# A change to a kernel

A Trainium2 kernel in raw Bass. Each change is traced through the code before it is run; then its result is given, and at the end why.

## The inputs

From the reference program:

~~~python
D_MODEL = 1024
BATCH = 1
SEQ = 256
DEPTH = 2
N_MIXERS = 4
GROUP_WIDTH = D_MODEL // N_MIXERS
HEADS = 4
HEAD_DIM = GROUP_WIDTH // HEADS
CONV_WIDTH = 3
SGU_CHUNK = 128
GLA_KEY_DIM = HEAD_DIM // 2
GLA_GATE_RANK = 16
GLA_GATE_NORMALIZER = 16.0
LA_CHUNK = 16
D_FF = 2816
N_EXPERTS = 8
TOP_K = 2
D_FF_EXPERT = 3584
N_MOD = 6
N_DENSE_LAYERS = (DEPTH + 1) // 2
N_MOE_LAYERS = DEPTH // 2
EPS = 1e-6
PROJ_SIZES = (
    GROUP_WIDTH, GROUP_WIDTH, GROUP_WIDTH,
    GROUP_WIDTH, GROUP_WIDTH,
    HEADS * GLA_KEY_DIM, HEADS * GLA_KEY_DIM, GROUP_WIDTH,
    GLA_GATE_RANK, GROUP_WIDTH,
    GROUP_WIDTH, GROUP_WIDTH, GROUP_WIDTH, GROUP_WIDTH,
)
IN_PROJ_WIDTH = sum(PROJ_SIZES)
N_HEADS = 16
HEAD_DIM_2 = D_MODEL // N_HEADS
HD = N_HEADS * HEAD_DIM_2
ROT_DIM = HEAD_DIM_2 // 4
ROPE_THETA = 500000.0
Q_BLOCK = 128
N_KV_GROUPS = 2
HEADS_PER_GROUP = N_HEADS // N_KV_GROUPS
CMP_LEN = 32
CMP_STRIDE = 16
CMP_HIDDEN = 256
SLC_LEN = 64
SLC_TOPK = 16
WIN = 512
def setup_inputs(seed=0):
    out = dict(first_inputs(seed))
    for name, value in second_inputs(seed + 1).items():
        if name != "x":
            out[name + "_2"] = value
    return out
def setup_inputs(seed=0):
    import zlib
    import numpy as np
    out = dict(_drawn_inputs(seed))
    spreads = {}
    factors = {'norm_ffn_g': 3.015,
     'sgu_norm_g': 8.0,
     'sgu_b': 8.0,
     'gla_b_gate': 5.515,
     'gla_norm_g': 7.513,
     'hgrn_lower_bounds': 3.35,
     'hgrn_norm_g': 8.0,
     'a_norm_2': 4.768,
     'a_b_f_2': 2.891,
     'a_q_gain_2': 8.0,
     'a_k_gain_2': 7.142,
     'kv_norm_2': 8.0,
     'kc_pe_2': 22.148,
     'vc_pe_2': 63.003,
     'kc_gain_2': 8.0,
     'ks_gain_2': 8.0,
     'kw_gain_2': 8.0,
     'b_norm_2': 8.0,
     'b_b_gate_2': 46.884,
     'b_q_gain_2': 8.0,
     'f_norm_2': 2.698,
     'f_conv_b_2': 5.654}
    for name, (base, spread) in spreads.items():
        noise = np.random.default_rng([zlib.crc32(name.encode()), seed]).standard_normal(out[name].shape)
        drawn = base * np.exp(spread * noise) if base else spread * noise
        out[name] = jnp.asarray(drawn.astype(out[name].dtype))
    for name, factor in factors.items():
        out[name] = (out[name] * factor).astype(out[name].dtype)
    return out
~~~

## The kernel

This version passes the check below. Parts that the changes do not touch are left out, as marked.

~~~python
from contextlib import ExitStack
import numpy as np
import concourse.bass as bass
from concourse import mybir
F32 = mybir.dt.float32
I32 = mybir.dt.int32
ALU = mybir.AluOpType
ACT = mybir.ActivationFunctionType
AX = mybir.AxisListType.X
P = 128
T = 256
NT = T // P
D = 1024
KD = D // P
# ... lines 15 to 17 left out
SETW = 3072
NSLOT = 7
# ... lines 20 to 22 left out
N_EXP = 8
# ... lines 24 to 27 left out
NH = 16
AUG = HD + 2
GRP = 2
# ... lines 31 to 39 left out
def _columns():
    at, out = 0, {}
# ... lines 42 to 52 left out
def _rows():
    at, out = 0, {}
    for name, n in [("og", 2 * 512), ("qk_g", 2 * HD), ("kc_g", HD), ("ks_g", HD), ("kw_g", HD),
                    ("bq_g", HD), ("b_bg", 48), ("inv", 8)]:
        out[name] = (at, n)
        at += n
    return out, at
ROW, NROW = _rows()
ADA_SETS = 2 * KD
IN_SETS = 8
# ... lines 63 to 68 stand in the diff
CMP_SETS = 3
BQ_SETS = 3
# ... lines 71 to 77 stand in the diff
def head_at(h):
    return (0, h, 32) if h < 4 else (1 + (h - 4) // 2, (h - 4) % 2, HD)
class Track:
    def __init__(self, eng, sems, own):
        self.e, self.sems, self.own = eng, sems, own
        self.made, self.seen = {}, {}
        self.units = 0
        self.full = 0
    def wait(self, event, n=1):
        self.seen[event] = self.seen.get(event, 0) + n
        self.e.wait_ge(self.sems(event), self.seen[event])
    def count_on(self, ins, event):
        self.made[event] = self.made.get(event, 0) + 1
        ins.then_inc(self.sems(event), 1)
    def done(self, ins, event=None):
        event = event or self.own
        self.count_on(ins, event)
        self.e.wait_ge(self.sems(event), self.made[event])
def program(nc, ins, out, upto=99):
    ctx = ExitStack()
    with ctx:
        def sb(name, shape, dt=F32):
            return ctx.enter_context(nc.sbuf_tensor(name, shape, dt))
        sem_of = {}
        def sems(name):
            if name not in sem_of:
                sem_of[name] = ctx.enter_context(nc.semaphore(name))
            return sem_of[name]
        ring = sb("ring", [P, NSLOT, SETW])
        x = sb("x", [P, NT, D])
        h_t = sb("h_t", [P, 2 * NH * AUG])[:, :]
        ym_t = sb("ym_t", [P, 2 * NH * AUG])[:, :]
        h_aug, y_aug = h_t, ym_t
        h_t = h_t[:, 0:KD * T].rearrange("p (k t) -> p k t", k=KD)
        ym_t = ym_t[:, 0:KD * T].rearrange("p (k t) -> p k t", k=KD)
        yacc_b = sb("yacc", [P, NT * D])[:, :]
        yacc = yacc_b.rearrange("p (a d) -> p a d", a=NT)
        proj = sb("proj", [P, 6144])[:, :]
        gate = sb("gate", [P, 2, D])
        scr = sb("scr", [P, 9400])[:, :]
# ... lines 118 to 121 left out
        ident = sb("ident", [P, P])
        cneg = sb("cneg", [P, P])
# ... lines 124 to 136 left out
        def stat(n, dt=F32):
            at_st[0] += n
            v = st[:, at_st[0] - n:at_st[0]]
            return v if dt == F32 else v.bitcast(dt)
        ssq, ms, rt, rstd = (stat(64) for _ in range(4))
        csil = stat(KD)
        amod = [stat(KD) for _ in range(2)]
        bmod = [stat(KD) for _ in range(2)]
        lb, oml = stat(2), stat(2)
        lbt = stat(8)
        comb = stat(NT * N_EXP).rearrange("p (a e) -> p a e", a=NT)
        lg = stat(NT * N_EXP)
        top8 = stat(NT * 8)
        idx8 = stat(NT * 8, mybir.dt.uint32)
        idxf = stat(NT * 8)
        gap2 = stat(NT * 2)
        nmx = stat(12).rearrange("p (b n) -> p b n", b=3)
        sms = stat(12).rearrange("p (b n) -> p b n", b=3)
        rgs = stat(12).rearrange("p (b n) -> p b n", b=3)
        bnst, mv = stat(12), stat(4)
        ones1 = stat(1)
        posi, posf = stat(3, I32), stat(3)
        pev = stat(1)
        assert at_st[0] <= 512
        ones = sb("ones", [P, P])
        iota8 = sb("iota8", [P, N_EXP])
        pf = proj[:, 0:FMB * T].rearrange("p (b t) -> p b t", b=FMB)
        pt = proj[:, FMB * T:FMB * T + NT * TMW].rearrange("p (a n) -> p a n", a=NT)
        adac = proj[:, 0:SETW]
        o8 = proj[:, 0:1024].rearrange("p (a n) -> p a n", a=NT)
        vm = proj[:, 1024:2048].rearrange("p (a n) -> p a n", a=2)
        QBDN = 3 * NCH * P
        qbd = scr[:, 0:QBDN + P]
# ... lines 170 to 175 left out
        zc = yacc_b[:, 0:512].rearrange("p (b t) -> p b t", b=2)
        oc = yacc_b[:, 512:1024].rearrange("p (b t) -> p b t", b=2)
        gl = yacc_b[0:16, 1600:1856]
        sgb = proj[:, 0:1024].rearrange("p (j t) -> p j t", j=4)
# ... lines 180 to 185 stand in the diff
        o_tok = yacc
        pb = [qkv[:, 0, i * 512:(i + 1) * 512] for i in range(3)]
        ptb = [qkv[:, 1, i * 512:(i + 1) * 512] for i in range(3)]
        kvt = scr[:, 4096:5120].rearrange("p (a n) -> p a n", a=NT)
        kk_t = scr[0:HD, 5120:6144].rearrange("p (b g t) -> p b g t", b=2, g=GRP)
        xr = scr[:, 6144:7168].rearrange("p (b g t) -> p b g t", b=2, g=GRP)
        hid, hid2 = (scr[:, 7168 + 120 * i:7288 + 120 * i] for i in range(2))
# ... lines 193 to 203 left out
        bank = [ctx.enter_context(nc.psum_tensor(f"bank{i}", [P, 512], F32)) for i in range(8)]
        def slot(n):
            return ring[:, n % NSLOT, :]
        def landed(e, n, it=0, k=0):
            v = 16 * (n // NSLOT + 1)
            e.wait_ge(sems(f"landed{n % NSLOT}"), v + it if k else v)
        block = ctx.enter_context(nc.Block())
        at = {}
# ... lines 212 to 223 left out
        def _(sp):
# ... lines 225 to 227 left out
            for j in range(NSLOT):
                sp.dma_start(ring[:, j, :], w[j]).then_inc(sems(f"landed{j}"), 16)
            turns = last // NSLOT - 1
            with sp.Fori(0, turns) as i:
                for j in range(NSLOT):
                    sp.wait_ge(sems(f"free{j}"), i + 1)
                    sp.dma_start(ring[:, j, :], w[bass.ds((i + 1) * NSLOT + j, 1)].rearrange("a p n -> (a p) n")
                                 ).then_inc(sems(f"landed{j}"), 16)
            for j in range(last - NSLOT * (turns + 1)):
                sp.wait_ge(sems(f"free{j}"), turns + 1)
                sp.dma_start(ring[:, j, :], w[NSLOT * (turns + 1) + j]).then_inc(sems(f"landed{j}"), 16)
# ... lines 239 to 242 left out
        def _(pool):
# ... lines 244 to 268 left out
            for e in range(N_EXP):
                g.done(pool.memset(iota8[:, e:e + 1], float(e)))
            g.done(pool.memset(ones1, 1.0))
            g.done(pool.memset(sct[:, :, :], 0.0))
            g.count_on(pool.memset(qbd, 0.0), "consts")
            for l in range(DEPTH if upto >= 3 else 1):
# ... lines 275 to 280 stand in the diff
            mm = nc.tensor.matmul
            def take():
                if g.units >= 4:
                    pe.wait_ge(sems("evacuated"), g.units - 3)
                g.units += 1
                return bank[(g.units - 1) % 4]
            def filled(ins):
                ins.then_inc(sems("filled"), 1)
            def release(ins, n):
                ins.then_inc(sems(f"free{n % NSLOT}"), 1)
            def all_out():
                pe.wait_ge(sems("evacuated"), g.units)
            def to_features(src, tiles=KD):
                for u in range(tiles // 2):
                    b = take()
                    for k in range(2):
                        for t in range(NT):
# ... lines 298 to 306 stand in the diff
                    pe.wait_ge(sems(f"free{n % NSLOT}"), n // NSLOT + 1)
                    b = take()
                    for j in range(2 * KD):
                        last = mm(b[:, j:j + 1], adac[:, j * P:(j + 1) * P], ones[:, 0:1], start=True, stop=True)
                    filled(last)
                    for hh in range(2):
                        b = take()
# ... lines 314 to 326 left out
            def mixers(l):
# ... lines 328 to 371 left out
                for t in range(NT):
                    for blk in range(3):
                        b = take()
                        hs, kd = heads(blk)
# ... lines 376 to 427 left out
            def ffn_group(n0, s0, g0, nsteps, dn, ds_, dg):
                def hidden(j):
                    n = n0 + j
                    pe.wait_ge(sems(f"landed{n % NSLOT}"), 16 * (n // NSLOT + 1) + 16 * dn)
                    if not (isinstance(ds_, int) and s0 + j + ds_ < 3):
                        pe.wait_ge(sems("act_ready"), s0 + j - 2 + ds_)
                    b = bank[j % 4]
                    w = slot(n)[:, 0:2 * KD * P].rearrange("p (u k f) -> p u k f", u=2, k=KD)
                    for u in range(2):
                        for k in range(KD):
                            last = mm(b[:, u * T:(u + 1) * T], w[:, u, k, :], h_t[:, k, :],
                                      start=(k == 0), stop=(k == KD - 1))
                    last.then_inc(sems("hidden_full"), 1)
                def output(j):
                    n = n0 + j
                    pe.wait_ge(sems("act_ready"), s0 + j + 1 + ds_)
                    if j == 0 and not (isinstance(dg, int) and g0 + dg == 0):
                        pe.wait_ge(sems("y_out"), 4 * (g0 + dg))
                    for t in range(NT):
                        for hh in range(2):
                            last = mm(bank[4 + 2 * t + hh][:, :], actb[:, j % 4, t * P:(t + 1) * P],
                                      slot(n)[:, 2 * KD * P + hh * 512:2 * KD * P + (hh + 1) * 512],
                                      start=(j == 0), stop=(j == nsteps - 1))
                    release(last, n)
                for j in range(nsteps):
                    hidden(j)
                    if j:
                        output(j - 1)
                output(nsteps - 1)
            def ffn(n0, s0, g0):
# ... lines 458 to 461 left out
                k = NSLOT * DENSE_GROUPS
                ffn_group(n0 + k, s0 + k, g0 + DENSE_GROUPS, DENSE_SETS - k, 0, 0, 0)
            def moe(n0):
                all_out()
                for t in range(NT):
                    b = take()
                    for k in range(KD):
# ... lines 469 to 478 stand in the diff
                        scores(i)
                    if 1 <= i <= units:
                        turn(i - 1)
                    if i >= 2:
                        values(i - 2)
            def forgetting():
# ... lines 485 to 512 left out
                def scores(i):
# ... lines 514 to 517 left out
                    L = P * (t + 1)
# ... lines 519 to 544 left out
            def shared_kv():
# ... lines 546 to 562 left out
                for which in range(2):
                    for m in range(2):
                        b = take()
                        for part in range(2):
                            for i in range(16):
# ... lines 568 to 571 left out
                                wt = slot(n)[:, (tile % 12) * 256 + m * P:(tile % 12) * 256 + (m + 1) * P]
# ... lines 573 to 605 left out
            def sparse():
# ... lines 607 to 628 left out
                def scores(i):
                    t, h = i // NH, i % NH
                    gg = h // (NH // GRP)
                    L = P * (t + 1)
# ... lines 633 to 636 left out
                    for kind in range(2):
                        if t:
                            mm(b[:, kind * T:kind * T + t * P], qh, kk_t[:, kind, gg, 0:t * P], start=True, stop=True)
                        dg = slice(kind * T + t * P, kind * T + L)
# ... lines 641 to 675 left out
            for l in range(DEPTH):
                if upto < (3 if l else 1):
                    break
                ada(l)
                norm_t()
                mixers(l)
# ... lines 682 to 688 stand in the diff
                    moe(at["ffn", 1])
            if upto >= 5:
                norm_t()
                forgetting()
                out_product(at["aout"])
                norm_t()
# ... lines 695 to 706 left out
        def _(dve):
            g = Track(dve, sems, "dve_step")
            v = nc.vector
            def full():
                g.full += 1
                g.units += 1
                dve.wait_ge(sems("filled"), g.full)
                return bank[(g.units - 1) % 4]
            def full_by_set(n):
                g.units += 1
                dve.wait_ge(sems(f"free{n % NSLOT}"), n // NSLOT + 1)
                return bank[(g.units - 1) % 4]
            def out_of(ins):
                g.done(ins, "evacuated")
            def rstd_of(p, n, scale):
                g.done(v.tensor_scalar(ms[0:p, 0:n], ssq[0:p, 0:n], scale, EPS, ALU.mult, ALU.add), "ms_ready")
                g.wait("rt_ready")
                g.done(v.reciprocal(rstd[0:p, 0:n], rt[0:p, 0:n]))
# ... lines 725 to 734 stand in the diff
                    for k in range(2):
                        f = 2 * u + k
                        src = bk[:, k * T:(k + 1) * T]
                        if b is None:
                            i = v.tensor_scalar(h_t[:, f, :], src, a[:, f:f + 1], None, ALU.mult)
                        else:
                            i = v.tensor_scalar(h_t[:, f, :], src, a[:, f:f + 1], b[:, f:f + 1], ALU.mult, ALU.add)
                        if k:
                            out_of(i)
                        else:
                            g.done(i)
# ... lines 746 to 749 left out
            def ada(l):
                for half in range(2):
                    for k in range(KD):
# ... lines 753 to 760 left out
                        i.then_inc(sems(f"free{n % NSLOT}"), 1)
                        dve.wait_ge(sems(f"free{n % NSLOT}"), n // NSLOT + 1)
                    bk = full()
# ... lines 764 to 774 left out
            def mixers(l):
                for s in range(IN_SETS):
                    n = at["in", l] + s
                    for blk in range(3):
                        fb = 3 * s + blk
                        if fb < FMB:
                            bk = full_by_set(n) if blk == 2 else full()
                            out_of(v.tensor_copy(pf[:, fb, :], bk[:, 0:T]))
                    if 3 * s + 2 >= FMB:
                        w, lo = (P, 0) if s == 4 else (COLS, P + (s - 5) * COLS)
                        for t in range(NT):
                            bk = full_by_set(n) if t == NT - 1 else full()
# ... lines 787 to 811 left out
                bk = full()
# ... lines 813 to 849 left out
                for t in range(NT):
                    for blk in range(3):
                        hs, kd = heads(blk)
# ... lines 853 to 862 left out
                        bk = bank[g.units % 4]
# ... lines 864 to 900 left out
            def out_product(n0, gated):
                n = n0 + OUT_SETS - 1
                dve.wait_ge(sems(f"free{n % NSLOT}"), n // NSLOT + 1)
                for t in range(NT):
                    for hh in range(2):
                        hs = slice(hh * 512, (hh + 1) * 512)
                        src = bank[4 + 2 * t + hh][:, :]
                        if gated:
                            g.done(v.tensor_tensor(yacc[:, t, hs], src, gate[:, 0, hs], ALU.mult))
                            src = yacc[:, t, hs]
                        g.done(v.tensor_tensor(x[:, t, hs], x[:, t, hs], src, ALU.add),
                               "x_ready" if t == NT - 1 and hh == 1 else None)
            def ffn_group(n0, s0, g0, nsteps, dn, ds_, dg, conv=None, cf=None):
                turn = 0 if isinstance(ds_, int) else dg
                for j in range(nsteps):
                    n = n0 + j
                    if conv is not None:
                        dve.wait_ge(sems("pre_g"), conv + j + 1 + ds_)
                        bk = bank[j % 4]
                        for tap in (1, 0):
                            d = 2 - tap
                            if tap == 0:
                                dve.wait_ge(sems("tap1"), 2 * (conv + j + 1 + ds_))
                            for u, buf in ((0, cgb), (1, cvb)):
                                wk = cols[:, bass.ds(cf(tap, u, j), 1)]
                                v.scalar_tensor_tensor(
                                    out=buf[:, j % 4, d:T], in0=bk[:, u * T:(u + 1) * T - d], scalar=wk,
                                    in1=buf[:, j % 4, d:T], op0=ALU.mult, op1=ALU.add
                                ).then_inc(sems("tap1" if tap else ("cg_ready", "cv_ready")[u]), 1)
                        dve.wait_ge(sems("cv_ready"), conv + j + 1 + ds_)
                    dve.wait_ge(sems("sg_ready"), s0 + j + 1 + ds_)
                    if not (isinstance(ds_, int) and s0 + j + ds_ < 3):
                        m = n - 3
                        dve.wait_ge(sems(f"free{m % NSLOT}"), m // NSLOT + 1 + turn)
                    second = bank[j % 4][:, T:2 * T] if conv is None else cvb[:, j % 4, :]
                    v.tensor_tensor(actb[:, j % 4, :], second, sgb[:, j % 4, :], ALU.mult
# ... lines 937 to 954 stand in the diff
                if gated:
                    for t in range(NT):
                        g.done(v.tensor_tensor(yacc[:, t, :], yacc[:, t, :], gate[:, 1, :], ALU.mult))
                g.done(v.tensor_tensor(x[:, :, :], x[:, :, :], yacc, ALU.add), last_event)
            def ffn(n0, s0, g0, conv=None, l=0, gated=False, last_event="x_ready"):
                g.done(v.memset(yacc_b, 0.0))
                def cf(tap, u, j, i=0):
# ... lines 962 to 972 left out
            def moe(n0):
# ... lines 974 to 976 left out
                for t in range(NT):
                    ts_ = slice(t * N_EXP, (t + 1) * N_EXP)
                    g.done(v.max(top8[:, ts_], lg[:, ts_]))
                    g.done(v.max_index(idx8[:, ts_], top8[:, ts_], lg[:, ts_]))
                g.done(v.tensor_copy(idxf, idx8))
                for t in range(NT):
                    g.done(v.tensor_tensor(gap2[:, t:t + 1], top8[:, 8 * t + 1:8 * t + 2], top8[:, 8 * t:8 * t + 1],
                                           ALU.subtract), "gap_ready" if t else None)
                g.wait("expgap_ready")
# ... lines 986 to 1003 stand in the diff
                g.done(v.tensor_tensor(dst, dst, gain[0:p, :].unsqueeze(1).to_broadcast([p, heads_, HD]), ALU.mult))
            def forgetting():
                for s in range(IN_SETS):
                    n = at["ain"] + s
                    for t in range(NT):
                        bk = full_by_set(n) if t == NT - 1 else full()
# ... lines 1010 to 1016 left out
                bk = full()
# ... lines 1018 to 1030 left out
                for t in range(NT):
                    for which, dst in ((0, hv), (1, yv)):
                        src = qkv[:, t, which * D:(which + 1) * D].rearrange("p (h v) -> p h v", v=HD)
# ... lines 1034 to 1040 left out
                for i in range(NT * NH + 2):
# ... lines 1042 to 1046 left out
                    if 1 <= i <= NT * NH:
                        k = i - 1
                        L = P * (k // NH + 1)
# ... lines 1050 to 1085 left out
            def shared_kv():
                n = at["kv"]
                for which in range(2):
                    bk = full()
                    src = bk[0:HD, :].rearrange("p (g t) -> p g t", g=GRP)
                    g.done(v.tensor_copy(xr[0:HD, which, :, :], src))
                    out_of(v.tensor_copy(xr[HD:P, which, :, 0:T - 1], src[:, :, 1:T]))
                for t in range(NT):
                    bk = full_by_set(n) if t else full()
                    out_of(v.tensor_copy(kvt[:, t, 0:P], bk[:, 0:P]))
                for t in range(NT):
                    bk = full_by_set(n + 1) if t else full()
                    out_of(v.tensor_copy(kvt[:, t, P:P + COLS], bk[:, 0:COLS]))
                for which in range(2):
                    for m in range(2):
                        if which == 1 and m == 1:
                            bk = full_by_set(at["cmp"] + CMP_SETS - 1)
# ... lines 1103 to 1140 left out
            def sparse():
                for s in range(BQ_SETS):
                    n = at["bq"] + s
                    w = COLS if s < 2 else 256
                    for t in range(NT):
                        bk = full_by_set(n) if t else full()
# ... lines 1147 to 1165 left out
                for i in range(NT * NH + 2):
                    if i < NT * NH:
# ... lines 1168 to 1170 left out
                        L = P * (t + 1)
# ... lines 1172 to 1177 left out
                    if 1 <= i <= NT * NH:
                        k = i - 1
                        L = P * (k // NH + 1)
# ... lines 1181 to 1183 left out
                    if i >= 2:
# ... lines 1185 to 1190 left out
                        bk = full()
# ... lines 1192 to 1224 left out
            for l in range(DEPTH):
# ... lines 1226 to 1228 left out
                    g.wait("csil_ready")
                ada(l)
                norm(amod[0], bmod[0])
                mixers(l)
# ... lines 1233 to 1239 stand in the diff
                    moe(at["ffn", 1])
            if upto >= 4:
                norm_stats()
                dve.wait_ge(sems("ld_final"), 16)
                for t in range(NT):
                    g.done(v.tensor_scalar(x[:, t, :], x[:, t, :], rstd[:, t:t + 1], None, ALU.mult))
# ... lines 1246 to 1257 left out
                g.done(v.tensor_copy(pev, ones1), "x_ready")
# ... lines 1259 to 1267 left out
        def _(act):
# ... lines 1269 to 1273 left out
            def norm(wait=True):
                if wait:
                    g.wait("x_ready")
                for t in range(NT):
                    g.done(a(yacc[:, t, :], x[:, t, :], ACT.Square, accum_out=ssq[:, t:t + 1]),
                           "ssq_ready" if t == NT - 1 else None)
                root(P, NT)
            def mixers(l):
# ... lines 1282 to 1291 left out
                g.done(a(ks, bmid, ACT.Exp, scale=-1.0), "exp_ready")
                g.wait("bl_ready")
                g.done(a(la, la, ACT.Exp))
                g.done(a(dec, bsum.rearrange("p b (c i) -> p b c i", i=CH)[:, :, :, CH - 1], ACT.Exp))
# ... lines 1296 to 1308 stand in the diff
                                  bias=cols[:, bass.ds(cb(u, j), 1)], scale=cols[:, bass.ds(cf(2, u, j), 1)])
# ... lines 1310 to 1316 stand in the diff
                def cb(u, j, i=0):
                    return COL["f_cb"][0] + l * 44 + 22 * u + j + i
                ffn_group(s0, NSLOT, 0, conv, cf, cb)
                with act.Fori(1, DENSE_GROUPS) as i:
                    ffn_group(s0, NSLOT, NSLOT * i, conv, lambda p, q, r: cf(p, q, r, NSLOT * i),
                              lambda q, r: cb(q, r, NSLOT * i))
# ... lines 1323 to 1325 left out
            act.dma_start(x[:, :, :], ins["x"].rearrange("b (a p) d -> p (b a) d", p=P)).then_inc(sems("ld_x"), 16)
            act.dma_start(cols[:, :], ins["cols"]).then_inc(sems("ld_cols"), 16)
            act.dma_start(rows[:, :], ins["rows"]).then_inc(sems("ld_rows"), 16)
            act.dma_start(posi, ins["pos"]).then_inc(sems("ld_pos"), 16)
            def load_layer(l):
# ... lines 1331 to 1333 left out
                act.dma_start(ws[:, :, :], ins["sgu_w"][l]).then_inc(sems(f"ld_ws{l}"), 16)
                act.dma_start(bs[:, :, :], ins["sgu_b"][l]).then_inc(sems(f"ld_ws{l}"), 16)
# ... lines 1336 to 1341 left out
            for l in range(DEPTH):
                if upto < (3 if l else 1):
                    break
                if l:
                    g.wait("x_ready")
                    load_layer(l)
                norm(wait=False)
# ... lines 1349 to 1351 left out
                g.wait("x_ready")
                if l:
                    act.dma_start(gate[:, 0, :], ins["final_g"].to_broadcast([P, D])).then_inc(sems("ld_final"), 16)
                norm(wait=False)
                if l == 0:
                    ffn(FFN_AT[0][0])
                else:
# ... lines 1359 to 1365 stand in the diff
                norm()
                g.wait("z_ready")
                g.done(a(fa, fz, ACT.Abs))
# ... lines 1369 to 1371 left out
                for i in range(NT * NH):
                    L = P * (i // NH + 1)
# ... lines 1374 to 1386 left out
            if upto >= 7:
# ... lines 1388 to 1391 left out
                for i in range(NT * NH):
                    L = P * (i // NH + 1)
# ... lines 1394 to 1469 left out
    for name, src in (("mix_g", "norm_mix_g"), ("ffn_g", "norm_ffn_g"), ("b_ada", "b_ada"), ("conv_w", "conv_w"),
                      ("sgu_g", "sgu_norm_g"), ("gla_bg", "gla_b_gate"), ("hgrn_lb", "hgrn_lower_bounds"),
                      ("a_norm", "a_norm_2"), ("kv_norm", "kv_norm_2"), ("b_norm", "b_norm_2"),
                      ("f_norm", "f_norm_2"), ("f_cw", "f_conv_w_2"), ("f_cb", "f_conv_b_2")):
# ... lines 1474 to 1522 left out
    ins = {k: nc.dram_tensor(f"in_{k}", a.shape, mybir.dt.from_np(a.dtype), kind="ExternalInput").ap()
           for k, a in arrays.items()}
# ... lines 1525 to 1528 left out
~~~

## The check

Each version is built for the chip and then run in the instruction-level simulator with its race detector on. The run must end, and the outputs must be finite and agree with the reference within bounds. A version can fail by a data race, a semaphore race, a deadlock, NaN or inf, wrong values, a read of memory that it has not written, or a refusal by the build. The simulator fills memory that was never written with NaN and refuses most reads of bytes that still belong to an earlier tile.

## Change 1, to the kernel above

~~~diff
--- before.py
+++ after.py
@@ -63,6 +63,7 @@
 OUT_SETS = 3
 DENSE_SETS = F_DENSE // P
 EXP_SETS = F_EXPERT // P
+CAP = P
 DENSE_GROUPS = DENSE_SETS // NSLOT
 QG = EXP_SETS // NSLOT
 KV_SETS = 2
@@ -71,7 +72,7 @@
 N_SETS = (DEPTH * (ADA_SETS + IN_SETS + OUT_SETS) + DENSE_SETS + N_EXP * EXP_SETS
           + IN_SETS + OUT_SETS + DENSE_SETS + KV_SETS + CMP_SETS + BQ_SETS + OUT_SETS + DENSE_SETS)
 FFN_AT = [(0, 0), (DENSE_SETS, DENSE_GROUPS + 1)]
-FFN_AT.append((FFN_AT[1][0] + N_EXP * EXP_SETS, FFN_AT[1][1] + N_EXP * QG))
+FFN_AT.append((FFN_AT[1][0] + N_EXP * EXP_SETS, FFN_AT[1][1]))
 FFN_AT.append((FFN_AT[2][0] + DENSE_SETS, FFN_AT[2][1] + DENSE_GROUPS + 1))
 def heads(blk):
     return ([0, 1, 2, 3], 32) if blk == 0 else ([2 + 2 * blk, 3 + 2 * blk], HD)
@@ -180,6 +181,19 @@
         actb = proj[:, 1024:2048].rearrange("p (j t) -> p j t", j=4)
         cgb = proj[:, 2048:3072].rearrange("p (j t) -> p j t", j=4)
         cvb = proj[:, 3072:4096].rearrange("p (j t) -> p j t", j=4)
+        xn_moe = proj[:, 4096:6144].rearrange("p (a d) -> p a d", a=NT)
+        hg = scr[:, 0:KD * CAP].rearrange("p (k s) -> p k s", k=KD)
+        pick, wpick = (scr[:, 1024 + 256 * i:1280 + 256 * i].rearrange("p (a s) -> p a s", a=NT) for i in range(2))
+        spread = scr[:, 1536:1792]
+        yg = scr[:, 1792:2816]
+        iota_s = scr[:, 2816:2944]
+        place, sel, combx, late = (scr[:, 2944 + 18 * i:2962 + 18 * i].rearrange("p (a e) -> p a e", a=NT)
+                                   for i in range(4))
+        onehot = scr[:, 3016:3024]
+        most, many = scr[:, 3024:3025], scr[:, 3025:3026].bitcast(I32)
+        counts = scr[:, 3026:3034]
+        late_w = scr[:, 4096:4096 + SETW]
+        before = scr[:, 7168:7296]
         qkv = proj.rearrange("p (a n) -> p a n", a=NT)
         q_t = scr[0:AUG, 0:4096].rearrange("p (h t) -> p h t", h=NH)
         k_t = scr[0:AUG, 4096:8192].rearrange("p (h t) -> p h t", h=NH)
@@ -275,6 +289,14 @@
                 pool.wait_ge(sems(f"ld_ws{l}"), 32)
                 g.count_on(pool.affine_select(out=ws[:, :, :], in_=ws[:, :, :], compare_op=ALU.is_ge, fill=0.0,
                                             base=0, pattern=[[0, 4], [1, P]], channel_multiplier=-1), "ws_ready")
+            if upto >= 4:
+                g.wait("many_ready")
+                with pool.If(pool.value_load(many[0:1, :], min_val=0, max_val=1)):
+                    with pool.Fori(0, N_EXP * EXP_SETS) as i:
+                        pool.wait_ge(sems("late_free"), i)
+                        pool.dma_start(late_w, ins["stream"][bass.ds(i + at["ffn", 1], 1)]
+                                       .rearrange("a p n -> (a p) n")).then_inc(sems("late_landed"), 16)
+                pool.nop()
         @block.tensor
         def _(pe):
             g = Track(pe, sems, "pe_step")
@@ -298,9 +320,9 @@
                             last = nc.tensor.transpose(b[:, (2 * k + t) * P:(2 * k + t + 1) * P],
                                                        src(t, 2 * u + k), ident[:, :])
                     filled(last)
-            def norm_t():
+            def norm_t(xn=yacc):
                 g.wait("xn_ready")
-                to_features(lambda t, k: yacc[:, t, k * P:(k + 1) * P])
+                to_features(lambda t, k: xn[:, t, k * P:(k + 1) * P])
             def ada(l):
                 for half in range(2):
                     n = at["ada", l] + KD * half + KD - 1
@@ -469,10 +491,95 @@
                         last = mm(b[:, 0:N_EXP], h_t[:, k, t * P:(t + 1) * P], col("router", k * N_EXP, N_EXP),
                                   start=(k == 0), stop=(k == KD - 1))
                     filled(last)
+                g.wait("sel_ready")
+                b = take()
+                mm(b[:, 0:8], before[:, :], sel[:, 0, 0:N_EXP], start=True, stop=True)
+                mm(b[:, 8:16], before[:, :], sel[:, 1, 0:N_EXP], start=True, stop=False)
+                mm(b[:, 8:16], ones[:, :], sel[:, 0, 0:N_EXP], start=False, stop=True)
+                for t in range(NT):
+                    mm(b[:, 16:24], ones[:, :], sel[:, t, 0:N_EXP], start=(t == 0), stop=(t == 1))
+                filled(mm(b[:, 128:256], ones[:, :], before[:, :], start=True, stop=True))
+                def gather(e1):
+                    for u in (1, 0):
+                        if u == 0 and not isinstance(e1, int):
+                            pe.wait_ge(sems("spread_out"), e1)
+                        if u == 1 and not isinstance(e1, int):
+                            pe.wait_ge(sems("scatter_out"), 2 * (e1 - 1))
+                        for k in range(4):
+                            for t in range(NT):
+                                f = 4 * u + k
+                                last = mm(bank[6 + u][:, k * CAP:(k + 1) * CAP], xn_moe[:, t, f * P:(f + 1) * P],
+                                          pick[:, t, :], start=(t == 0), stop=(t == 1))
+                        last.then_inc(sems("gather_full"), 1)
+                def group(n0, q):
+                    s0 = FFN_AT[1][0]
+                    def hidden(j):
+                        n = n0 + j
+                        pe.wait_ge(sems(f"landed{n % NSLOT}"), 16 * (n // NSLOT + 1) + 16 * q)
+                        pe.wait_ge(sems("act_ready"), s0 + j - 2 + NSLOT * q)
+                        b = bank[j % 4]
+                        w = slot(n)[:, 0:2 * KD * P].rearrange("p (u k f) -> p u k f", u=2, k=KD)
+                        for u in range(2):
+                            for k in range(KD):
+                                last = mm(b[:, u * CAP:(u + 1) * CAP], w[:, u, k, :], hg[:, k, :],
+                                          start=(k == 0), stop=(k == KD - 1))
+                        last.then_inc(sems("hidden_full"), 1)
+                    def output(j):
+                        n = n0 + j
+                        pe.wait_ge(sems("act_ready"), s0 + j + 1 + NSLOT * q)
+                        if j == 0:
+                            pe.wait_ge(sems("yg_out"), 2 * q)
+                        for hh in range(2):
+                            last = mm(bank[4 + hh][:, :], actb[:, j % 4, 0:CAP],
+                                      slot(n)[:, 2 * KD * P + hh * 512:2 * KD * P + (hh + 1) * 512],
+                                      start=(j == 0), stop=(j == NSLOT - 1))
+                        release(last, n)
+                    for j in range(NSLOT):
+                        hidden(j)
+                        if j > 1:
+                            output(j - 2)
+                    output(NSLOT - 2)
+                    output(NSLOT - 1)
                 all_out()
-                s0, g0 = FFN_AT[1]
-                with pe.Fori(0, N_EXP * QG) as i:
-                    ffn_group(n0, s0, g0, NSLOT, i, NSLOT * i, i)
+                pe.wait_ge(sems("pick_ready"), 2)
+                gather(0)
+                with pe.Fori(0, N_EXP) as e:
+                    pe.wait_ge(sems("gather_out"), 2 * e + 2)
+                    pe.wait_ge(sems("scatter_out"), 2 * e)
+                    with pe.Fori(0, QG) as i:
+                        group(n0, QG * e + i)
+                    pe.wait_ge(sems("pick_ready"), 4 * e + 6)
+                    for t in range(NT):
+                        last = nc.tensor.transpose(bank[6][:, t * P:(t + 1) * P], wpick[:, t, :], ident[:, :])
+                    last.then_inc(sems("spread_full"), 1)
+                    gather(e + 1)
+                    pe.wait_ge(sems("yg_out"), 2 * QG * (e + 1))
+                    for t in range(NT):
+                        if t:
+                            pe.wait_ge(sems("gather_out"), 2 * e + 4)
+                        for hh in range(2):
+                            last = mm(bank[4 + 2 * t + hh][:, :], spread[:, t * P:(t + 1) * P],
+                                      yg[:, hh * 512:(hh + 1) * 512], start=True, stop=True)
+                        last.then_inc(sems("scatter_full"), 1)
+                g.wait("many_ready")
+                with pe.If(pe.value_load(many[0:1, :], min_val=0, max_val=1)):
+                    with pe.Fori(0, N_EXP * EXP_SETS) as i:
+                        pe.wait_ge(sems("late_landed"), 16 * (i + 1))
+                        w = late_w[:, 0:2 * KD * P].rearrange("p (u k f) -> p u k f", u=2, k=KD)
+                        for u in range(2):
+                            for k in range(KD):
+                                last = mm(bank[0][:, u * T:(u + 1) * T], w[:, u, k, :], h_t[:, k, :],
+                                          start=(k == 0), stop=(k == KD - 1))
+                        last.then_inc(sems("late_hidden"), 1)
+                        pe.wait_ge(sems("late_act"), i + 1)
+                        pe.wait_ge(sems("late_out"), 4 * i)
+                        for t in range(NT):
+                            for hh in range(2):
+                                last = mm(bank[4 + 2 * t + hh][:, :], actb[:, 0, t * P:(t + 1) * P],
+                                          late_w[:, 2 * KD * P + hh * 512:2 * KD * P + (hh + 1) * 512],
+                                          start=True, stop=True)
+                        last.then_inc(sems("late_free"), 1)
+                pe.nop()
             def attention(units, scores, turn, values):
                 for i in range(units + 2):
                     if i < units:
@@ -682,7 +789,7 @@
                 out_product(at["out", l])
                 if upto < (4 if l else 2):
                     break
-                norm_t()
+                norm_t(xn_moe if l else yacc)
                 if l == 0:
                     ffn(at["ffn", 0], *FFN_AT[0])
                 else:
@@ -725,10 +832,11 @@
             def norm_stats():
                 g.wait("ssq_ready")
                 rstd_of(P, NT, 1.0 / D)
-            def norm(a, b=None):
+            def norm(a, b=None, xn=None):
+                xn = yacc if xn is None else xn
                 norm_stats()
                 for t in range(NT):
-                    g.done(v.tensor_scalar(yacc[:, t, :], x[:, t, :], rstd[:, t:t + 1], None, ALU.mult),
+                    g.done(v.tensor_scalar(xn[:, t, :], x[:, t, :], rstd[:, t:t + 1], None, ALU.mult),
                            "xn_ready" if t == NT - 1 else None)
                 for u in range(KD // 2):
                     bk = full()
@@ -937,18 +1045,13 @@
                                     ).then_inc(sems("act_ready"), 1)
                 n = n0 + nsteps - 1
                 dve.wait_ge(sems(f"free{n % NSLOT}"), n // NSLOT + 1 + turn)
-            def group_out(g0, dg, weight=None):
+            def group_out(g0, dg):
                 if not (isinstance(dg, int) and g0 + dg == 0):
                     dve.wait_ge(sems("y_out"), 4 * (g0 + dg))
                 for t in range(NT):
                     for hh in range(2):
                         hs = slice(hh * 512, (hh + 1) * 512)
-                        if weight is None:
-                            i = v.tensor_tensor(yacc[:, t, hs], bank[4 + 2 * t + hh][:, :], yacc[:, t, hs], ALU.add)
-                        else:
-                            i = v.scalar_tensor_tensor(out=yacc[:, t, hs], in0=bank[4 + 2 * t + hh][:, :],
-                                                       scalar=comb[:, t, bass.ds(weight, 1)],
-                                                       in1=yacc[:, t, hs], op0=ALU.mult, op1=ALU.add)
+                        i = v.tensor_tensor(yacc[:, t, hs], bank[4 + 2 * t + hh][:, :], yacc[:, t, hs], ALU.add)
                         i.then_inc(sems("y_out"), 1)
             def ffn_end(groups, gated, last_event="x_ready"):
                 dve.wait_ge(sems("y_out"), 4 * groups)
@@ -986,18 +1089,112 @@
                 g.done(v.tensor_scalar(gap2[:, 2:4], gap2[:, 0:2], 1.0, None, ALU.add))
                 g.done(v.reciprocal(gap2[:, 2:4], gap2[:, 2:4]))
                 g.done(v.tensor_tensor(gap2[:, 0:2], gap2[:, 0:2], gap2[:, 2:4], ALU.mult))
-                for t in range(NT):
-                    g.done(v.tensor_scalar(comb[:, t, :], iota8[:, :], idxf[:, 8 * t:8 * t + 1],
-                                           gap2[:, 2 + t:3 + t], ALU.is_equal, ALU.mult))
-                    g.done(v.tensor_scalar(top8[:, 0:8], iota8[:, :], idxf[:, 8 * t + 1:8 * t + 2],
-                                           gap2[:, t:t + 1], ALU.is_equal, ALU.mult))
-                    g.done(v.tensor_tensor(comb[:, t, :], comb[:, t, :], top8[:, 0:8], ALU.add))
+                g.done(v.memset(combx, 0.0))
+                g.done(v.memset(place, -1.0))
+                g.done(v.tensor_scalar(before, cneg[:, :], 0.0, None, ALU.is_lt))
+                for t in range(NT):
+                    for r in range(2):
+                        at_ = idxf[:, 8 * t + r:8 * t + r + 1]
+                        wt = gap2[:, 2 + t:3 + t] if r == 0 else gap2[:, t:t + 1]
+                        if r == 0:
+                            g.done(v.tensor_scalar(sel[:, t, 0:N_EXP], iota8[:, :], at_, None, ALU.is_equal))
+                            g.done(v.tensor_scalar(combx[:, t, 0:N_EXP], sel[:, t, 0:N_EXP], wt, None, ALU.mult))
+                        else:
+                            g.done(v.tensor_scalar(onehot, iota8[:, :], at_, None, ALU.is_equal))
+                            g.done(v.scalar_tensor_tensor(out=combx[:, t, 0:N_EXP], in0=onehot, scalar=wt,
+                                                          in1=combx[:, t, 0:N_EXP], op0=ALU.mult, op1=ALU.add))
+                            g.done(v.tensor_tensor(sel[:, t, 0:N_EXP], sel[:, t, 0:N_EXP], onehot, ALU.add),
+                                   "sel_ready" if t else None)
+                bk = full()
+                g.done(v.tensor_copy(iota_s, bk[:, 128:256]))
+                g.done(v.tensor_copy(counts, bk[:, 16:24]))
+                for t in range(NT):
+                    i = v.scalar_tensor_tensor(out=place[:, t, 0:N_EXP], in0=bk[:, 8 * t:8 * t + 8], scalar=1.0,
+                                               in1=sel[:, t, 0:N_EXP], op0=ALU.add, op1=ALU.mult)
+                    if t:
+                        out_of(i)
+                    else:
+                        g.done(i)
+                for t in range(NT):
+                    g.done(v.tensor_scalar(place[:, t, 0:N_EXP], place[:, t, 0:N_EXP], -1.0, None, ALU.add))
+                    g.done(v.scalar_tensor_tensor(out=late[:, t, 0:N_EXP], in0=place[:, t, 0:N_EXP],
+                                                  scalar=CAP - 0.5, in1=combx[:, t, 0:N_EXP],
+                                                  op0=ALU.is_gt, op1=ALU.mult))
+                g.done(v.tensor_reduce(most, counts, AX, ALU.max))
+                g.done(v.tensor_scalar(many, most, CAP + 0.5, None, ALU.is_gt), "many_ready")
                 g.done(v.memset(yacc_b, 0.0))
-                s0, g0 = FFN_AT[1]
-                with dve.Fori(0, N_EXP * QG) as i:
-                    ffn_group(n0, s0, g0, NSLOT, i, NSLOT * i, i)
-                    group_out(g0, i, i // QG)
-                ffn_end(g0 + N_EXP * QG, True)
+                def picks(e):
+                    for t in range(NT):
+                        v.tensor_scalar(pick[:, t, :], iota_s, place[:, t, bass.ds(e, 1)], None, ALU.is_equal
+                                        ).then_inc(sems("pick_ready"), 1)
+                def gathered():
+                    for u in (1, 0):
+                        for k in range(4):
+                            f = 4 * u + k
+                            i = v.tensor_scalar(hg[:, f, :], bank[6 + u][:, k * CAP:(k + 1) * CAP],
+                                                amod[1][:, f:f + 1], bmod[1][:, f:f + 1], ALU.mult, ALU.add)
+                            i.then_inc(sems("gather_out" if k == 3 else "gather_part"), 1)
+                def wait_gather(e):
+                    dve.wait_ge(sems("gather_full"), 2 * e + 2)
+                picks(0)
+                wait_gather(0)
+                gathered()
+                s0 = FFN_AT[1][0]
+                with dve.Fori(0, N_EXP) as e:
+                    for t in range(NT):
+                        v.tensor_scalar(wpick[:, t, :], iota_s, place[:, t, bass.ds(e, 1)],
+                                        combx[:, t, bass.ds(e, 1)], ALU.is_equal, ALU.mult
+                                        ).then_inc(sems("pick_ready"), 1)
+                    picks(e + 1)
+                    dve.wait_ge(sems("scatter_full"), 2 * e)
+                    v.memset(yg, 0.0).then_inc(sems("yg_clear"), 1)
+                    dve.wait_ge(sems("yg_clear"), e + 1)
+                    with dve.Fori(0, QG) as i:
+                        q = QG * e + i
+                        for j in range(NSLOT):
+                            dve.wait_ge(sems("sg_ready"), s0 + j + 1 + NSLOT * q)
+                            m = n0 + j - 3
+                            dve.wait_ge(sems(f"free{m % NSLOT}"), m // NSLOT + 1 + q)
+                            v.tensor_tensor(actb[:, j % 4, 0:CAP], bank[j % 4][:, CAP:2 * CAP], sgb[:, j % 4, 0:CAP],
+                                            ALU.mult).then_inc(sems("act_ready"), 1)
+                        n = n0 + NSLOT - 1
+                        dve.wait_ge(sems(f"free{n % NSLOT}"), n // NSLOT + 1 + q)
+                        dve.wait_ge(sems("yg_out"), 2 * q)
+                        for hh in range(2):
+                            hs = slice(hh * 512, (hh + 1) * 512)
+                            v.tensor_tensor(yg[:, hs], bank[4 + hh][:, :], yg[:, hs], ALU.add
+                                            ).then_inc(sems("yg_out"), 1)
+                    dve.wait_ge(sems("spread_full"), e + 1)
+                    v.tensor_copy(spread, bank[6][:, 0:NT * P]).then_inc(sems("spread_out"), 1)
+                    wait_gather(e + 1)
+                    gathered()
+                    for t in range(NT):
+                        dve.wait_ge(sems("scatter_full"), 2 * e + t + 1)
+                        for hh in range(2):
+                            hs = slice(hh * 512, (hh + 1) * 512)
+                            v.tensor_tensor(yacc[:, t, hs], bank[4 + 2 * t + hh][:, :], yacc[:, t, hs], ALU.add
+                                            ).then_inc(sems("scatter_out" if hh else "scatter_part"), 1)
+                dve.wait_ge(sems("scatter_out"), 2 * N_EXP)
+                dve.wait_ge(sems("scatter_part"), 2 * N_EXP)
+                with dve.If(dve.value_load(many[0:1, :], min_val=0, max_val=1)):
+                    with dve.Fori(0, N_EXP * EXP_SETS) as i:
+                        dve.wait_ge(sems("late_silu"), i + 1)
+                        v.tensor_tensor(actb[:, 0, :], bank[0][:, T:2 * T], sgb[:, 0, :], ALU.mult
+                                        ).then_inc(sems("late_act"), 1)
+                        dve.wait_ge(sems("late_free"), i + 1)
+                        dve.wait_ge(sems("late_out"), 4 * i)
+                        for t in range(NT):
+                            for hh in range(2):
+                                hs = slice(hh * 512, (hh + 1) * 512)
+                                v.scalar_tensor_tensor(out=yacc[:, t, hs], in0=bank[4 + 2 * t + hh][:, :],
+                                                       scalar=late[:, t, bass.ds(i // EXP_SETS, 1)],
+                                                       in1=yacc[:, t, hs], op0=ALU.mult, op1=ALU.add
+                                                       ).then_inc(sems("late_out"), 1)
+                    dve.wait_ge(sems("late_out"), 4 * N_EXP * EXP_SETS)
+                dve.nop()
+                for t in range(NT):
+                    g.done(v.tensor_tensor(yacc[:, t, :], yacc[:, t, :], gate[:, 1, :], ALU.mult))
+                g.done(v.tensor_tensor(x[:, :, :], x[:, :, :], yacc, ALU.add), "x_ready")
             def head_norm(dst, src, p, heads_, idx, gain, width):
                 r = rstd[0:p, idx:idx + heads_].unsqueeze(2).to_broadcast([p, heads_, HD])
                 g.done(v.tensor_tensor(dst, src, r, ALU.mult))
@@ -1233,7 +1430,7 @@
                 out_product(at["out", l], True)
                 if upto < (4 if l else 2):
                     break
-                norm(amod[1], bmod[1])
+                norm(amod[1], bmod[1], xn_moe if l else None)
                 if l == 0:
                     ffn(at["ffn", 0], *FFN_AT[0], gated=True)
                 else:
@@ -1296,13 +1493,13 @@
                 g.done(a(bsum, bsum, ACT.Exp), "exp2_ready")
                 g.done(a(pt[:, :, R8:R8 + 512], pt[:, :, R8:R8 + 512], ACT.Silu), "r_ready")
                 root(P, 16)
-            def ffn_group(s0, nsteps, ds_, conv=None, cf=None, cb=None):
+            def ffn_group(s0, nsteps, ds_, conv=None, cf=None, cb=None, width=T):
                 for j in range(nsteps):
                     act.wait_ge(sems("hidden_full"), s0 + j + 1 + ds_)
                     if not (isinstance(ds_, int) and s0 + j + ds_ < 3):
                         act.wait_ge(sems("act_ready"), s0 + j - 2 + ds_)
                     bk = bank[j % 4]
-                    src = bk[:, 0:T]
+                    src = bk[:, 0:width]
                     if conv is not None:
                         for u, buf in ((0, cgb), (1, cvb)):
                             i = a(buf[:, j % 4, :], bk[:, u * T:(u + 1) * T], ACT.Identity,
@@ -1310,7 +1507,7 @@
                             i.then_inc(sems("pre_g" if u else "pre_v"), 1)
                         act.wait_ge(sems("cg_ready"), conv + j + 1 + ds_)
                         src = cgb[:, j % 4, :]
-                    a(sgb[:, j % 4, :], src, ACT.Silu).then_inc(sems("sg_ready"), 1)
+                    a(sgb[:, j % 4, 0:width], src, ACT.Silu).then_inc(sems("sg_ready"), 1)
             def ffn(s0, conv=None, l=0):
                 def cf(tap, u, j, i=0):
                     return COL["f_cw"][0] + (l * 3 + tap) * 44 + 22 * u + j + i
@@ -1359,7 +1556,14 @@
                     g.wait("gap_ready")
                     g.done(a(gap2[:, 0:2], gap2[:, 0:2], ACT.Exp), "expgap_ready")
                     with act.Fori(0, N_EXP * QG) as i:
-                        ffn_group(FFN_AT[1][0], NSLOT, NSLOT * i)
+                        ffn_group(FFN_AT[1][0], NSLOT, NSLOT * i, width=CAP)
+                    g.wait("many_ready")
+                    with act.If(act.value_load(many[0:1, :], min_val=0, max_val=1)):
+                        with act.Fori(0, N_EXP * EXP_SETS) as i:
+                            act.wait_ge(sems("late_hidden"), i + 1)
+                            act.wait_ge(sems("late_act"), i)
+                            a(sgb[:, 0, :], bank[0][:, 0:T], ACT.Silu).then_inc(sems("late_silu"), 1)
+                    act.nop()
             if upto >= 4:
                 norm()
             if upto >= 5:
~~~

### Trace

Step 1. The diff, in order.
- CAP = 128. `FFN_AT[2]` drops `N_EXP * QG` from its y_out base.
- New views: xn_moe (proj 4096:6144), and in scr: hg, pick, wpick, spread, yg, iota_s, place/sel/combx/late, onehot, most, many, counts, late_w, before.
- Pool: after many_ready, a value load, a conditional DMA loop, then nop.
- PE: norm_t(xn); ranking matmuls in a taken bank; gather (banks 7, 6), group (0–3, 4–5), spread (6), scatter (4–7), conditional late path.
- DVE: norm(xn), group_out without weights, routing tables, expert loop, late path.
- ACT: a width argument, CAP columns, conditional late Silu.

Step 2. Views. place..late take 4*18 columns, 2944 to 3016; onehot ends at 3024, most 3025, many 3026, counts 3034. late_w ends at 7168, where before starts and runs to 7296, below 9400. In proj, cvb ends at 4096, where xn_moe starts. No overlap among these live tensors, and no SBUF growth.

Step 3. Ranking. `before` is `cneg < 0`; the lines filling cneg are left out, but its name and its query-by-key use suggest negative where column > row. Then `mm(b[:, 0:8], before, sel)` gives each token the count of earlier ones; tile 1 adds tile 0's total. `ones.T @ before` has column sums 0..127, which is iota_s. Do the start flags harm open groups? The Trainium skill's PSUM page says a first matmul clears written-bits over the bank, not data; each group here is finished before the next starts. place = (rank+1)*sel-1, so unselected tokens hold -1 and match no slot. sel is written before sel_ready, counts and iota_s before their readers through `g.done`. The place instruction has one PSUM input and one SBUF input, which is legal.

Step 4. Column 8. `picks(e + 1)` at e = 7 reads place[:, t, 8]. place was memset to -1 over all nine columns, and only 0:8 are rewritten. pick becomes zero, so hg becomes bmod: finite and unused.

Step 5. Gather counts. picks(0) gives pick_ready 2; PE waits 2. gather(0) raises gather_full to 2; DVE's wait is 2*0+2. gathered raises gather_out to 2; PE's loop top asks 2. At e = 0 wpick and picks(1) raise pick_ready to 6 = 4*0+6; at e = 3 to 18; at e = 7 to 34. gather_full is 4 after e = 0 and 18 after e = 7, equal to DVE's 2*(e+1)+2.

Step 6. Do only the last increments of gathered cover the k = 0..2 writes, whose gather_part nobody awaits? They are earlier instructions of one VectorE queue, which the PSUM page calls strict FIFO, and the counted k = 3 instruction follows them. The same holds for scatter_part ahead of scatter_out; scatter_part is also awaited at the loop's end.

Step 7. Group loop, s0 = 22, QG = 4. At q = 0, j = 0: hidden waits act_ready 20, with 22 already made. At j = 2 hidden(2) waits 22, then output(0) waits act_ready 23. DVE act(3) waits for the release of n0, made by output(0), which PE issues after hidden(2) and before hidden(3). No cycle. At q = 1, j = 0: hidden waits 27 (act 4 of group 0), with output(5) and output(6) already issued. Last, q = 31: hidden(6) waits 22+4+217 = 243 and final act_ready is 246, which is FFN_AT[2][0]. yg_out: PE waits 2q before rewriting banks 4–5, DVE waits 2q before its next add; first add follows yg_clear e+1.

Step 8. Bank sharing at an expert's end. PE transposes into bank 6 after gather_out 2e+2 and scatter_out 2e, so DVE has read it. Scatter t = 0 writes banks 4–5 after yg_out 8(e+1); t = 1 writes 6–7 after gather_out 2e+4. The next expert's banks 4–5 wait scatter_out 2(e+1). Together with gather's `spread_out` wait before it rewrites bank 6, these waits separate every PE write here from its DVE reader.

Step 9. yacc across experts: the add of e+1 awaits scatter_full, which PE raises only past scatter_out 2(e+1). Closed by the loop-top wait.

Step 10. Late path. i = 0: DMA, late_landed 16, hidden into bank 0, Silu, late_act 1, then banks 4–7. late_act 1 comes after DVE's scatter waits, so those banks are free. i = 1: Pool waits late_free 1; PE's outputs wait late_out 4. i = 223: late_landed 3584, late_out 892; DVE ends at 896. late holds weights only for ranks above 127, so no token counts twice. h_t still carries all tokens.

Step 11. y_out: the new mixture makes no y_out; base FFN_AT[1][1] = 4 for the next FFN agrees.

Step 12. The register loads of `many`, at scr column 3025. PE and ACT continue after their loads into work whose semaphores DVE later awaits. Pool, when many is 0, skips its DMAs and executes `pool.nop()` with no increment. q_t, scr 0:4096, covers that byte on partition 0 and belongs to the following attention; its writing lines are left out. No printed line orders Pool's load before that overwrite. With many = 1 the DMA, late_landed, PE and late_free chain orders it. In time, Pool loads just after many_ready, while DVE has eight experts to run first, so the value read is right; whether this small read counts as a race depends on whether the detector follows register loads, which the printed lines do not show.

Step 13. Weighing. Counts, banks and arithmetic agree throughout. The one open exposure is Pool's unordered load of many when no expert overflows: a possible data race, harmless to values. The riskiest new access otherwise is scatter into banks 6–7, closed by `pe.wait_ge(sems("gather_out"), 2 * e + 4)`. The forecast is a pass, with a data race as the main alternative.

Verdict before the run: it passes the check (chance of passing: 60 in 100).

### Result

The version failed with a data race.

~~~text
RaceCondition: Single-core race (core 0)
WRITE(scr) without proper synchronization with prior op READ(scr) which is Pool_sequencer instruction #46, but this WRITE is only synchronized with Pool_sequencer instructions through #45.
Prior Instruction I-198 :  PL TensorLoad wait:S[many_ready]>=1 out=[R[Pool_tmp_load_scr_197]] in=[dt.int32@scr_set+3025:[[9400, 1], [1, 1]]] 
Current Instruction I-6423 : DVE TensorTensor wait:S[dve_step]>=270 out=[dt.float32@scr_set+2048:[[9400, 128], [1, 2048]]] in=[dt.float32@proj_set+3072:[[6144, 128], [1, 2048]], dt.float32@proj_set+3072:[[6144, 128], [1, 2048]]] op=AluOpType.mult  update:S[dve_step]++1
~~~

## Trying a fix

Step 12 found this fault: Pool's load I-198, sequencer #46, reads scr+3025, and DVE's I-6423 rewrites scr columns 2048 to 4095 knowing Pool only through #45. The repair gives `many` a `stat` column that no printed line rewrites, covering every engine's load.

~~~diff
--- before.py
+++ after.py
@@ -159,4 +159,5 @@
         posi, posf = stat(3, I32), stat(3)
         pev = stat(1)
+        many = stat(1, I32)
         assert at_st[0] <= 512
         ones = sb("ones", [P, P])
@@ -191,5 +192,5 @@
                                    for i in range(4))
         onehot = scr[:, 3016:3024]
-        most, many = scr[:, 3024:3025], scr[:, 3025:3026].bitcast(I32)
+        most = scr[:, 3024:3025]
         counts = scr[:, 3026:3034]
         late_w = scr[:, 4096:4096 + SETW]
~~~

The printed `stat` calls reach column 452, so `many` makes 453, below the asserted 512. It is written once, before `many_ready`, and nothing printed writes it again, so Pool's load needs no further ordering. No count changes. The run stopped inside the attention after the mixture, so a fault in a later layer could still show, or a left-out line may touch that column. Both seem unlikely. Chance of passing: 86 in 100.

The patched version passed the check.

The run confirms that no access in it races with the loads of `many` once the flag has its own column; it was not run on a chip. The patch cures the fault by ending the reuse, adds no wait, and gives up one spare `stat` column. That DVE had not synchronised with Pool's load suggests `many` was 0, so the late branch likely stays untested. "The run stopped inside the attention" rests partly on left-out lines.

## Why change 1 failed

The rule that decides the case comes from the message: a sequencer's register load is a tracked read, so any reuse of its bytes must be ordered after it. `g.wait("many_ready")` orders only the write of the flag before the load. Before the change Pool made no load of a flag from `scr`, so the reuse of that buffer had no such reader to wait for.

On a chip the overview page calls unsynchronised access to one memory a real hazard, and a load taken after I-6423 would steer the branch by foreign bits. DVE has eight experts to run first, so such a delay is improbable; it was not run on a chip.

The trace in hindsight. Step 12 found the place: "No printed line orders Pool's load before that overwrite." It then left open whether "the detector follows register loads", and Step 13 called the exposure "harmless to values" and forecast a pass. Both leaned on elapsed time, which orders nothing between engines; an unordered read and write of the same bytes fits the check's own listed data race.

The printed code sufficed: `q_t = scr[0:AUG, 0:4096]` marks the column as reused by the next attention, the load carries no `then_inc`, and Pool issues nothing in the printed lines afterwards that DVE awaits.

Step 12 also guessed the writer. The message shows a DVE multiply of `proj` from 3072 by itself, likely the squares of `qkv` for tile 1, rather than a write of `q_t`. Step 2's "No overlap among these live tensors" compared the new views with one another and did not ask how long `many` stays live for Pool. The recounted semaphore numbers in Steps 5, 7 and 10 hold, and the patched version keeps them.

To carry over. When a change makes an engine load a register, such as a branch flag, from a reused buffer, find the next writer of those bytes and the semaphore by which it waits for that load; if a branch follows, look with it not taken as well as taken. Elapsed time on another engine is not that order.
